# A change to a kernel

A Trainium2 kernel in Tile. Each change is traced through the code before it is run; then its result is given, and at the end why.

## The inputs

From the reference program:

~~~python
D_MODEL = 4096
BATCH = 1
SEQ = 256
DEPTH = 1
A_KDIM = 128
A_VDIM = 128
A_WIDTH = D_MODEL // 2
A_HEADS = A_WIDTH // A_VDIM
A_KWIDTH = A_HEADS * A_KDIM
CHUNK = 64
B_HEAD_DIM = 128
B_WIDTH = D_MODEL // 2
B_HEADS = B_WIDTH // (2 * B_HEAD_DIM)
B_QK_WIDTH = B_HEADS * 2 * B_HEAD_DIM
Q_BLOCK = 128
NORM_EPS = 1e-6
SUBLN_EPS = 1e-5
NEG_INF = -1e30
kernel_name = "hgrn2_diffattn_gated_hybrid"
_drawn_inputs = setup_inputs
def setup_inputs(seed: int = 0) -> dict:
    key = jax.random.key(seed)
    ks = jax.random.split(key, 16)
    n_in = 2 * A_KWIDTH + 2 * A_WIDTH + 2 * B_QK_WIDTH + 2 * B_WIDTH + 2 * D_MODEL
    f32 = jnp.float32
    return {
        "x": jax.random.normal(ks[0], (BATCH, SEQ, D_MODEL), f32),
        "norm_w": 1.0 + 0.02 * jax.random.normal(ks[1], (DEPTH, D_MODEL), f32),
        "w_in": jax.random.normal(ks[2], (DEPTH, D_MODEL, n_in), f32) * D_MODEL ** -0.5,
        "lower_bound_table": 1.0 + 0.1 * jax.random.normal(ks[3], (DEPTH + 1, A_KWIDTH), f32),
        "hgrn_norm_w": 1.0 + 0.02 * jax.random.normal(ks[4], (DEPTH, A_VDIM), f32),
        "lambda_q1": 0.1 * jax.random.normal(ks[5], (DEPTH, B_HEAD_DIM), f32),
        "lambda_k1": 0.1 * jax.random.normal(ks[6], (DEPTH, B_HEAD_DIM), f32),
        "lambda_q2": 0.1 * jax.random.normal(ks[7], (DEPTH, B_HEAD_DIM), f32),
        "lambda_k2": 0.1 * jax.random.normal(ks[8], (DEPTH, B_HEAD_DIM), f32),
        "subln_w": 1.0 + 0.02 * jax.random.normal(ks[9], (DEPTH, 2 * B_HEAD_DIM), f32),
        "w_branch_a": jax.random.normal(ks[10], (DEPTH, A_WIDTH, D_MODEL), f32) * A_WIDTH ** -0.5,
        "w_branch_b": jax.random.normal(ks[11], (DEPTH, B_WIDTH, D_MODEL), f32) * B_WIDTH ** -0.5,
        "w_out": jax.random.normal(ks[12], (DEPTH, D_MODEL, D_MODEL), f32) * D_MODEL ** -0.5,
        "final_w": 1.0 + 0.02 * jax.random.normal(ks[13], (D_MODEL,), f32),
    }
def setup_inputs(seed=0):
    import zlib
    import numpy as np
    out = dict(_drawn_inputs(seed))
    spreads = {}
    factors = {'norm_w': 3.172,
     'hgrn_norm_w': 8.0,
     'lambda_q1': 2.817,
     'lambda_k2': 8.0,
     'subln_w': 8.0,
     'final_w': 2.882}
    for name, (base, spread) in spreads.items():
        noise = np.random.default_rng([zlib.crc32(name.encode()), seed]).standard_normal(out[name].shape)
        drawn = base * np.exp(spread * noise) if base else spread * noise
        out[name] = __import__('jax').numpy.asarray(drawn.astype(out[name].dtype))
    for name, factor in factors.items():
        out[name] = (out[name] * factor).astype(out[name].dtype)
    return out
~~~

## The kernel

This version passes the check below. Parts that the changes do not touch are left out, as marked.

~~~python
from collections import deque
from contextlib import ExitStack
import concourse.bass as bass
import concourse.tile as tile
from concourse import mybir
from concourse.masks import make_identity
from concourse._compat import with_exitstack
F32 = mybir.dt.float32
F32R = mybir.dt.float32r
AF = mybir.ActivationFunctionType
ALU = mybir.AluOpType
AX = mybir.AxisListType
PSUM = bass.MemoryType.PSUM
DRAM = bass.MemoryType.DRAM
P = 128
D = 4096
S = 256
KT = D // P
CHUNK = 64
NCH = S // CHUNK
# ... lines 21 to 25 left out
NORM_EPS = 1e-6
SUBLN_EPS = 1e-5
NEG = -1e30
LAM_INIT = 0.2
SCALE = 128 ** -0.5
PIECE = 2048
LOAD_AHEAD = 3
# ... lines 33 to 39 stand in the diff
    nc = tc.nc
    act, dve, pool, pe = nc.scalar, nc.vector, nc.gpsimd, nc.tensor
    const = ctx.enter_context(tc.tile_pool(name="const", bufs=1))
    uy = ctx.enter_context(tc.tile_pool(name="uy", bufs=8))
# ... lines 44 to 52 stand in the diff
    warm = const.tile([P, 1], F32, name="warm")
    dve.memset(warm, 0.0)
    act.activation(warm, warm, AF.Copy)
    idle = const.tile([P, 512], mybir.dt.bfloat16, name="idle")
    dve.memset(idle, 0.0)
    ps_idle = acc.tile([P, 512], F32, name="ps_idle", tag="acc")
    for _ in range(10):
        pe.matmul(ps_idle, idle[:, :P], idle, start=True, stop=True)
    nw_sb = const.tile([P, KT], F32, name="nw_sb")
    pool.dma_start(nw_sb, nw)
    ident = const.tile([P, P], F32, name="ident")
    make_identity(nc, ident)
    ones = const.tile([P, P], F32, name="ones")
    pool.memset(ones, 1.0)
    eps_a = const.tile([P, 1], F32, name="eps_a")
    pool.memset(eps_a, NORM_EPS)
    eps_b = const.tile([P, 1], F32, name="eps_b")
    pool.memset(eps_b, SUBLN_EPS)
# ... lines 71 to 81 stand in the diff
                t = wraw.tile([P, PIECE], F32, name="w", tag="w")
                self.raw[i] = t
                self.loaded += 1
                if i > 1:
                    m = HALF if i < HEAD else PIECE
                    for c in range(0, PIECE, m):
# ... lines 88 to 118 stand in the diff
        q.dma_start(t[:, k : k + n], xT[:, 4 * c + k : 4 * c + k + n, :])
    def split_u(c, t, ut, ks=range(4)):
        for k in ks:
            kt = 4 * c + k
            act.activation(ut[:, k, 0, :], t[:, k, :], AF.Copy, scale=nw_sb[:, kt : kt + 1])
            dve.scalar_tensor_tensor(
                ut[:, k, 1, :], t[:, k, :], nw_sb[:, kt : kt + 1], f32(ut[:, k, 0, :]),
                op0=ALU.mult, op1=ALU.subtract,
            )
    rstd = const.tile([P, 2], F32, name="rstd")
    rstd_bc = const.tile([P, S], F32, name="rstd_bc")
    ssq_x = const.tile([P, 2, 4], F32, name="ssq_x")
    def x_square(i, t):
        r, c = i // 4, i % 4
        nc.sync.dma_start(t, x[r * P : (r + 1) * P, c * 1024 : (c + 1) * 1024])
        act.activation(t, t, AF.Square, accum_out=ssq_x[:, r, c : c + 1])
    def x_rstd():
        ms = const.tile([P, 2], F32, name="ms")
        dve.tensor_reduce(ms, ssq_x, axis=AX.X, op=ALU.add)
        act.activation(ms, ms, AF.Sqrt, scale=1.0 / D, bias=eps_a)
        dve.reciprocal(rstd, ms)
        for t in range(2):
            dve.tensor_scalar(rstd_bc[:, t * P : (t + 1) * P], ident, rstd[:, t : t + 1], None, op0=ALU.mult)
    def x_rstd_bc():
        ps = mx.tile([P, 512], F32, name="ps_r", tag="mx")
        pe.matmul(ps[:, :S], ones, rstd_bc, start=True, stop=True)
        act.activation(rstd_bc, ps[:, :S], AF.Copy)
    todo = deque()
    def step():
        if todo:
            f = todo.popleft()
            if f is not None:
                f()
    def mm_stat(ps, wh, wl, ut, k, first, last):
        pe.matmul(ps, wh, ut[:, k].rearrange("p a s -> p (a s)"), start=first, stop=False)
        pe.matmul(ps[:, :S], wl, ut[:, k, 0, :], start=False, stop=last)
    def sum_halves(ps, dst=None):
        t = gp.tile([P, S], F32, name="half", tag="gt")
        act.activation(t, ps[:, S:], AF.Copy)
        dst = t if dst is None else dst
        dve.tensor_tensor(dst, ps[:, :S], t, op=ALU.add)
        return dst
    def scaled(ps, dst):
# ... lines 162 to 177 stand in the diff
    def stat_unit(m, done):
        st = {}
        def fn(n, hi, lo):
            if n == 0:
                st["ps"] = acc.tile([P, 512], F32, name="ps_s", tag="acc")
            for k in range(8):
                kt = 8 * n + k
                mm_stat(st["ps"], hi[:, k * P : (k + 1) * P], lo[:, k * P : (k + 1) * P],
                        u[kt // 4], kt % 4, kt == 0, kt == KT - 1)
            if n == 3:
                done(st["ps"])
        add([w_stat[m, 0], w_stat[m, 1]], fn)
    def kout_unit(b, done, pre=None):
        st = {}
        def fn(n, hi, lo):
            if n == 0:
                st["ps"] = [acc.tile([P, 512], F32, name=f"ps_k{j}", tag="acc") for j in range(4)]
            if pre:
                pre(n)
            for j in range(4):
                for k in range(2):
                    o = k * 512 + j * P
                    kt = 2 * n + k
                    mm_stat(st["ps"][j], hi[:, o : o + P], lo[:, o : o + P], u[kt // 4], kt % 4, kt == 0, kt == KT - 1)
            if n == 15:
                for j in range(4):
                    done(j, st["ps"][j])
        add([w_mov[b, n] for n in range(8)], fn)
    def mov_mm(ps, ut, k, wh, wl, first, last, ts=(0, 1)):
        for t in ts:
            uh = ut[:, k, 0, t * P : (t + 1) * P]
            ul = ut[:, k, 1, t * P : (t + 1) * P]
            pe.matmul(ps[t], uh, wh, start=first, stop=False)
            pe.matmul(ps[t], uh, wl, start=False, stop=False)
            pe.matmul(ps[t], ul, wh, start=False, stop=last)
    def mov_unit(srcs, src_tiles, done, start=None):
        st = {}
        def fn(n, hi, lo):
            if n == 0:
                st["ps"] = [acc.tile([P, 512], F32, name=f"ps_m{t}", tag="acc") for t in range(2)]
                if start:
                    start(st)
            for k in range(2):
                kt = 2 * n + k
                mov_mm(st["ps"], src_tiles[kt // 4], kt % 4, hi[:, k * 512 : (k + 1) * 512],
                       lo[:, k * 512 : (k + 1) * 512], kt == 0, kt == KT - 1)
# ... lines 224 to 261 stand in the diff
    slw_sb = const.tile([P, 2], F32, name="slw_sb")
    nlam = const.tile([P, 1], F32, name="nlam")
    cmask = const.tile([P, S], F32, name="cmask")
    o_dram = [dram.tile([P, 4, S], F32, name=f"o_dram{g}") for g in range(8)]
    g_dram = [[dram.tile([P, 512], F32, name=f"g_dram{b}_{t}") for t in range(2)] for b in range(16)]
    def tables():
        t2 = const.tile([P, 2, A_HEADS], F32, name="t2")
# ... lines 269 to 275 left out
        for r in range(2):
            dve.tensor_tensor(t2[:, r, :], t2[:, r, :], mxt, op=ALU.subtract)
        act.activation(t2, t2, AF.Exp)
        dve.tensor_tensor(mxt, t2[:, 0, :], t2[:, 1, :], op=ALU.add)
        dve.reciprocal(mxt, mxt)
        dve.tensor_tensor(lb, t2[:, 0, :], mxt, op=ALU.mult)
        dve.tensor_scalar(oml, lb, -1.0, 1.0, op0=ALU.mult, op1=ALU.add)
        pr = const.tile([P, 2], F32, name="pr")
        dve.tensor_tensor(pr, lv[:, 0:2], lv[:, 2:4], op=ALU.mult)
        ps = mx.tile([P, 512], F32, name="ps_l", tag="mx")
        pe.matmul(ps[:, 0:2], ones, pr, start=True, stop=True)
        act.activation(pr, ps[:, 0:2], AF.Exp)
        dve.tensor_tensor(nlam, pr[:, 1:2], pr[:, 0:1], op=ALU.subtract)
        dve.tensor_scalar(nlam, nlam, LAM_INIT, None, op0=ALU.subtract)
        dve.tensor_scalar(slw_sb, slw_sb, 1.0 - LAM_INIT, None, op0=ALU.mult)
        pool.memset(cmask, 1.0)
        pool.memset(cmask.rearrange("p (c s) -> p c s", s=CHUNK)[:, :, 0:1], 0.0)
    with tc.tile_pool(name="tmp", bufs=1) as tmp:
        dist = tmp.tile([P, S], F32, name="dist")
        def big(tag):
            return tmp.tile([P, 4, S], F32, name=tag, tag=tag)
# ... lines 297 to 300 left out
        def rows(t):
            return fl(t).rearrange("p (t c) -> p t c", t=2)
        def finish(T, seg, eps, scale, slot):
            n = 1024 // seg
            o, sq, g = T["o"], T["sq"], T["g"]
            def stats():
                ss = tmp.tile([P, n], F32, name="ss", tag="ss", bufs=2)
                dve.tensor_reduce(ss, fl(sq).rearrange("p (n c) -> p n c", c=seg), axis=AX.X, op=ALU.add)
                act.activation(ss, ss, AF.Sqrt, scale=1.0 / seg, bias=eps)
                dve.reciprocal(ss, ss)
                T["ss"] = ss
            def gate():
                sg = big("sg")
                act.activation(fl(sg), fl(g), AF.Sigmoid)
                pool.tensor_tensor(fl(sg), fl(sg), fl(g), op=ALU.mult)
                T["silu"] = sg
            def apply():
                o3 = fl(o).rearrange("p (n c) -> p n c", c=seg)
                dve.tensor_tensor(o3, o3, T["ss"].unsqueeze(2).to_broadcast([P, n, seg]), op=ALU.mult)
                dve.tensor_tensor(fl(o), fl(o), fl(T["silu"]), op=ALU.mult)
            def turn():
                oT = big("oT")
                for tb in range(2):
                    ps = mx.tile([P, 4, P], F32, name="ps_t", tag="mx")
                    for j in range(4):
                        pe.transpose(ps[:, j], rows(o)[:, tb, j * P : (j + 1) * P], ident)
                    c = slice(tb * P, (tb + 1) * P)
                    if len(scale) == 1:
                        act.activation(oT[:, :, c], ps, AF.Copy, scale=scale[0])
                    else:
                        for i in range(2):
                            act.activation(oT[:, i::2, c], ps[:, i::2], AF.Copy, scale=scale[i])
                pool.dma_start(o_dram[slot], oT)
            return [gate, stats, apply, turn]
        def rows_done(T, k, then):
            def d(st):
                t = T[k] = big(k)
                for i in range(2):
                    act.activation(rows(t)[:, i], st["ps"][i], AF.Copy, scale=rstd[:, i : i + 1])
                todo.extend(then)
            return d
        def hgrn_group(g):
# ... lines 343 to 345 left out
            heads = slice(g * HPG, (g + 1) * HPG)
            def chunks(t):
                return t.rearrange("p h (c s) -> p h c s", s=CHUNK)
            def s1a():
                z, sg = T["z"], big("sg")
                act.activation(fl(sg), fl(z), AF.Sigmoid)
                act.activation(fl(z), fl(z), AF.Sigmoid, scale=-1.0)
# ... lines 353 to 397 left out
            def pv(tb):
                def f():
# ... lines 400 to 408 left out
                    pf = ps.rearrange("p h c -> p (h c)")
# ... lines 410 to 434 left out
            if g == 0:
# ... lines 436 to 442 left out
                for k in range(2):
                    load_x(1, xt[1], 2 * k, 2)
                    stream.load_part(1, 1024 * k, 1024)
                load_x(2, xt[2])
                split_u(0, xt.pop(0), u[0])
            for j in range(HPG):
                stat_unit(g * HPG + j, q_done(j))
            mov_unit([w_mov[12 + g, n] for n in range(8)], u, rows_done(T, "g", []))
            mov_unit([w_mov[4 + g, n] for n in range(8)], u, rows_done(T, "v", [pv(0), pv(1), end]))
        def attn_group(g):
            T = {}
            T["q"], T["k"] = big("q"), big("z")
            def soft(hh):
                def f():
                    H = g * BHPG + hh
                    q, k = T["q"], T["k"]
                    bias = tmp.tile([P, S], F32, name="bias", tag="bias")
                    slope = 2.0 ** (-8.0 * (H + 1.0) / B_HEADS)
                    dve.tensor_scalar(bias, dist, -slope, None, op0=ALU.mult)
                    pool.affine_select(bias[:, P:S], bias[:, P:S], pattern=[[-1, P]], base=0,
                                       channel_multiplier=1, compare_op=ALU.is_ge, fill=NEG)
                    e0 = tmp.tile([P, 2, P], F32, name="e0", tag=f"e0{hh}")
                    e1 = tmp.tile([P, 2, S], F32, name="e1", tag=f"e1{hh}")
                    for qb, e in ((0, e0), (1, e1)):
                        n = P * (qb + 1)
                        ps = mx.tile([P, 512], F32, name="ps_s2", tag="mx")
# ... lines 469 to 472 left out
                        bb = bias[:, S - n : S]
                        for i in range(2):
                            dve.scalar_tensor_tensor(e[:, i], p3[:, i], SCALE, bb, op0=ALU.mult, op1=ALU.add)
                        nm = tmp.tile([P, 2], F32, name="nm", tag="nm", bufs=4)
                        sm = tmp.tile([P, 2], F32, name="sm", tag="sm", bufs=4)
                        dve.tensor_reduce(nm, e, axis=AX.X, op=ALU.max, negate=True)
                        for i in range(2):
                            act.activation(e[:, i], e[:, i], AF.Exp, bias=nm[:, i : i + 1], accum_out=sm[:, i : i + 1])
                        dve.reciprocal(sm, sm)
                        dve.tensor_tensor(sm[:, 1:2], sm[:, 1:2], nlam, op=ALU.mult)
                        dve.tensor_scalar(e[:, 1], e[:, 1], sm[:, 1:2], None, op0=ALU.mult)
                        dve.scalar_tensor_tensor(e[:, 0], e[:, 0], sm[:, 0:1], e[:, 1], op0=ALU.mult, op1=ALU.add)
                    T["e", hh] = (e0, e1)
                return f
            def transp(hh):
                def f():
                    e0, e1 = T["e", hh]
                    ps = mx.tile([P, 512], F32, name="ps_at", tag="mx")
                    pe.transpose(ps[:, 0:P], e0[:, 0, :], ident)
                    pe.transpose(ps[:, P:S], e1[:, 0, 0:P], ident)
                    pe.transpose(ps[:, S : S + P], e1[:, 0, P:S], ident)
                    aT = tmp.tile([P, 3 * P], F32, name="aT", tag=f"aT{hh}")
                    act.activation(aT, ps[:, : 3 * P], AF.Copy)
                    T["aT", hh] = aT
                return f
            def pv(hh):
                def f():
                    if hh == 0:
                        T["o"], T["sq"] = big("o"), big("sq")
                    aT, v = T["aT", hh], rows(T["v"])
                    c = slice(hh * 256, (hh + 1) * 256)
                    ps = mx.tile([P, 2, 256], F32, name="ps_pv", tag="mx")
                    pe.matmul(ps[:, 0], aT[:, 0:P], v[:, 0, c], start=True, stop=True)
                    pe.matmul(ps[:, 1], aT[:, P:S], v[:, 0, c], start=True, stop=False)
                    pe.matmul(ps[:, 1], aT[:, S : S + P], v[:, 1, c], start=False, stop=True)
                    act.activation(rows(T["o"])[:, :, c], ps, AF.Copy)
                    act.activation(rows(T["sq"])[:, :, c], ps, AF.Square)
                return f
            def end():
                todo.extend(finish(T, 256, eps_b, [slw_sb[:, 0:1], slw_sb[:, 1:2]], 4 + g))
            def q_done(j):
                return lambda ps: scaled(ps, T["q"][:, j])
            def k_done(j):
                def d(ps):
                    scaled(ps, T["k"][:, j])
                    if j == 3:
                        todo.extend([soft(0), soft(1), transp(0), transp(1)])
# ... lines 520 to 524 left out
            mov_unit([w_mov[16 + g, n] for n in range(8)], u, rows_done(T, "g", []))
            mov_unit([w_mov[8 + g, n] for n in range(8)], u, rows_done(T, "v", [pv(0), pv(1), end]))
        pool.iota(dist, pattern=[[-1, S]], base=P, channel_multiplier=1, allow_small_or_imprecise_dtypes=True)
        XTAG = ("o", "sq", "g", "oT")
        xt = {c: big(XTAG[c]) for c in range(3)}
        todo.extend([None, None, tables, None])
        todo.extend([lambda i=i: x_square(i, big(XTAG[i % 2])) for i in range(8)])
        todo.extend([x_rstd, x_rstd_bc])
        for g in range(A_GROUPS):
            hgrn_group(g)
            run()
# ... lines 536 to 666 stand in the diff
    return w.reshape(k // 2048, 16, P, n // P, P).transpose(3, 0, 2, 1, 4).reshape(n // P, k // 2048, P, PIECE)
def _mov(w):
    k, n = w.shape
    return w.reshape(k // 512, 4, P, n // 512, 512).transpose(3, 0, 2, 1, 4).reshape(n // 512, k // 512, P, PIECE)
def _wide(w):
    k, n = w.shape
    w = w.reshape(k // 256, 2, P, n // 1024, 2, 512).transpose(3, 0, 2, 1, 4, 5).reshape(n // 1024, k // 256, P, 4, 512)
    return w[:, :, :, [1, 0, 2, 3]].reshape(n // 1024, k // 256, P, PIECE)
def kernel(x, norm_w, w_in, lower_bound_table, hgrn_norm_w, lambda_q1, lambda_k1,
           lambda_q2, lambda_k2, subln_w, w_branch_a, w_branch_b, w_out, final_w):
# ... lines 677 to 679 left out
    a = {n: np.asarray(v) for n, v in dict(
        x=x, norm_w=norm_w, w_in=w_in, lbt=lower_bound_table, hnw=hgrn_norm_w, lq1=lambda_q1, lk1=lambda_k1,
        lq2=lambda_q2, lk2=lambda_k2, slw=subln_w, wa=w_branch_a, wb=w_branch_b, wo=w_out, fw=final_w).items()}
    w = a["w_in"][0]
    c = [0, 2048, 4096, 6144, 8192, 10240, 12288, 14336, 16384, 20480, 24576]
    aq, af, ai, ag, bq, bk, bv, bg, ga, gb = (w[:, c[i] : c[i + 1]] for i in range(10))
    ins = {
        "xT": a["x"][0].T.reshape(KT, P, S).transpose(1, 0, 2),
        "x": a["x"][0],
        "nw": a["norm_w"][0].reshape(KT, P).T,
        "w_stat": np.concatenate([_stat(t) for t in (aq, bq, bk)]),
# ... lines 691 to 697 stand in the diff
        "slw": a["slw"].reshape(2, P).T,
        "fw": a["fw"],
    }
    ins = {n: np.ascontiguousarray(v) for n, v in ins.items()}
    nc = bacc.Bacc("TRN2", target_bir_lowering=False, num_devices=1)
    aps = [nc.dram_tensor(f"in_{n}", v.shape, mybir.dt.from_np(v.dtype), kind="ExternalInput").ap() for n, v in ins.items()]
    o = nc.dram_tensor("out_0", _OUT, F32, kind="ExternalOutput").ap()
    with tile.TileContext(nc) as tc:
        trunk_kernel(tc, *aps, o)
    r = run_bass_kernel_spmd(nc, [{f"in_{n}": v for n, v in ins.items()}], core_ids=[0])
    return r.results[0]["out_0"].reshape(1, S, D)
~~~

## The check

Each version is built for the chip and then run in the instruction-level simulator with its race detector on. The run must end, and the outputs must be finite and agree with the reference within bounds. A version can fail by a data race, a semaphore race, a deadlock, NaN or inf, wrong values, a read of memory that it has not written, or a refusal by the build. The simulator fills memory that was never written with NaN and refuses most reads of bytes that still belong to an earlier tile. Tile gives a tile its slot at its first write; tiles of one tag take their slots in the order in which the code first writes them, while other ready work may be reordered; a deadlock over slots is found when the kernel is built.

## Change 1, to the kernel above

~~~diff
--- before.py
+++ after.py
@@ -33,7 +33,6 @@
 HALF = PIECE // 2
 SPLIT_AHEAD = 3
 HEAD = 4
-KEEP = 10
 AHEAD = 100
 @with_exitstack
 def trunk_kernel(ctx, tc, xT, x, nw, w_stat, w_mov, w_gate, w_branch, w_out, lbt, hnw, lamv, slw, fw, out):
@@ -44,9 +43,10 @@
     wraw = ctx.enter_context(tc.tile_pool(name="wraw", bufs=3))
     whi = ctx.enter_context(tc.tile_pool(name="whi", bufs=4))
     wlo = ctx.enter_context(tc.tile_pool(name="wlo", bufs=4))
-    gp = ctx.enter_context(tc.tile_pool(name="gp", bufs=4))
-    acc = ctx.enter_context(tc.tile_pool(name="acc", bufs=4, space=PSUM))
-    mx = ctx.enter_context(tc.tile_pool(name="mx", bufs=4, space=PSUM))
+    gp = ctx.enter_context(tc.tile_pool(name="gp", bufs=6))
+    early = ctx.enter_context(ExitStack())
+    acc = early.enter_context(tc.tile_pool(name="acc", bufs=4, space=PSUM))
+    mx = early.enter_context(tc.tile_pool(name="mx", bufs=4, space=PSUM))
     dram = ctx.enter_context(tc.tile_pool(name="dram", bufs=1, space=DRAM))
     def f32(ap):
         return ap.bitcast(F32)
@@ -71,11 +71,22 @@
     class Stream:
         def __init__(self):
             self.src = []
+            self.kind = []
+            self.chunks = []
+            self.first = []
             self.raw = {}
             self.split = {}
-            self.keep = {}
             self.loaded = 0
             self.done = 0
+            self.ring = [(whi, wlo)]
+            self.at = 0
+            self.ahead = SPLIT_AHEAD
+        def append(self, src, kind):
+            i = len(self.src)
+            self.src.append(src)
+            self.kind.append(kind)
+            self.first.append(len(self.chunks))
+            self.chunks.extend((i, c) for c in range(4 if kind == "S" else 2))
         def load_to(self, n):
             while self.loaded < min(n, len(self.src)):
                 i = self.loaded
@@ -88,31 +99,45 @@
                         self.load_part(i, c, m)
         def load_part(self, i, c, n):
             nc.sync.dma_start(self.raw[i][:, c : c + n], self.src[i][:, c : c + n])
+        def tiles(self):
+            a, b = self.ring[self.at % len(self.ring)]
+            self.at += 1
+            hi = a.tile([P, HALF], F32R, name="hi", tag="hi")
+            lo = b.tile([P, HALF], F32R, name="lo", tag="lo")
+            return hi, lo
+        def sums(self, i):
+            w = self.raw[i]
+            t = self.raw[i, "T"] = self.tp.tile([P, 1536], F32, name="wt", tag="wt")
+            dve.tensor_tensor(w[:, 0:512], w[:, 0:512], w[:, 512:1024], op=ALU.add)
+            dve.tensor_tensor(t[:, 0:512], w[:, 0:512], w[:, 1536:2048], op=ALU.subtract)
+            dve.tensor_tensor(
+                t[:, 512:1536].rearrange("p (a c) -> p a c", a=2), w[:, 512:1536].rearrange("p (a c) -> p a c", a=2),
+                t[:, 0:512].unsqueeze(1).to_broadcast([P, 2, 512]), op=ALU.subtract,
+            )
         def split_to(self, n):
-            while self.done < min(n, 2 * len(self.src)):
-                i = self.done
-                self.load_to(i // 2 + 1)
-                t = self.raw[i // 2]
-                if i % 2:
-                    del self.raw[i // 2]
-                t = t[:, (i % 2) * HALF : (i % 2 + 1) * HALF]
-                if i in self.keep:
-                    hi, lo = self.keep.pop(i)
-                else:
-                    hi = whi.tile([P, HALF], F32R, name="hi", tag="hi")
-                    lo = wlo.tile([P, HALF], F32R, name="lo", tag="lo")
-                m = HALF // 2 if i < HEAD else HALF
+            while self.done < min(n, len(self.chunks)):
+                i, c = self.chunks[self.done]
+                self.load_to(i + 1)
+                hi, lo = self.tiles()
                 with tc.high_priority(AHEAD):
-                    for c in range(0, HALF, m):
-                        act.activation(hi[:, c : c + m], t[:, c : c + m], AF.Copy)
-                        dve.tensor_tensor(lo[:, c : c + m], t[:, c : c + m], f32(hi[:, c : c + m]), op=ALU.subtract)
-                self.split[i] = (hi, lo)
+                    if self.kind[i] == "S" and c == 0:
+                        self.sums(i)
+                    t = self.raw[i] if c < 2 else self.raw[i, "T"]
+                    o = (c % 2) * HALF
+                    w = HALF if c < 3 else 512
+                    m = HALF // 2 if i < HEAD // 2 else w
+                    for k in range(0, w, m):
+                        act.activation(hi[:, k : k + m], t[:, o + k : o + k + m], AF.Copy)
+                        dve.tensor_tensor(lo[:, k : k + m], t[:, o + k : o + k + m], f32(hi[:, k : k + m]), op=ALU.subtract)
+                if c == (3 if self.kind[i] == "S" else 1):
+                    del self.raw[i]
+                    self.raw.pop((i, "T"), None)
+                self.split[self.done] = (hi, lo)
                 self.done += 1
         def take(self, i):
-            self.split_to(2 * i + SPLIT_AHEAD)
-            yield self.split.pop(2 * i)
-            self.split_to(2 * i + 1 + SPLIT_AHEAD)
-            yield self.split.pop(2 * i + 1)
+            for n in range(self.first[i], self.first[i] + (4 if self.kind[i] == "S" else 2)):
+                self.split_to(n + self.ahead)
+                yield self.split.pop(n)
     stream = Stream()
     u = [uy.tile([P, 4, 2, S], F32R, name="u", tag="uy") for _ in range(8)]
     def load_x(c, t, k=0, n=4, q=nc.sync):
@@ -162,16 +187,18 @@
         t = sum_halves(ps)
         dve.tensor_tensor(dst, t, rstd_bc, op=ALU.mult)
     plan = []
-    def add(srcs, fn):
+    def add(srcs, fn, kinds=None, post=None):
         for n, s in enumerate(srcs):
-            stream.src.append(s)
-            plan.append((n, fn))
+            stream.append(s, kinds[n] if kinds else "P")
+            plan.append((n, fn, kinds, post))
     def run():
         for i in range(run.at, len(plan)):
-            n, fn = plan[i]
+            n, fn, kinds, post = plan[i]
             stream.load_to(i + LOAD_AHEAD)
             for r, (hi, lo) in enumerate(stream.take(i)):
-                fn(2 * n + r, hi, lo)
+                fn((n, r) if kinds else 2 * n + r, hi, lo)
+            if post:
+                post(n)
             step()
         run.at = len(plan)
     run.at = 0
@@ -224,38 +251,123 @@
             if n == 15:
                 done(st)
         add(srcs, fn)
-    def wide_unit(srcs, src_tiles, done):
-        st = {}
-        last = 2 * len(srcs) - 1
-        def cols(r, n):
-            c = n if r % 2 else 1 - n
-            return slice(c * 512, (c + 1) * 512)
+    ORDER = (("P1", "p5"), (0, 1), ("P6", "P7"), (2,))
+    def block(t, n):
+        return 2 * t + n
+    def wide_unit(srcs, kinds, pf, sf, bank, final, post=None, tail=1, kt0=0):
+        last = len(srcs) - 1
+        left = {}
+        for kind in kinds:
+            for b in (("P1", "p5", "P6", "P7", 0, 1, 2) if kind == "S" else (0, 0, 1, 1, 2, 2, 3, 3)):
+                left[b] = left.get(b, 0) + 3
+        mixed = "S" in kinds
+        ps, sb, held, todo_b = {}, {}, {}, []
+        def mm(b, uh, ul, wh, wl):
+            if b not in ps:
+                ps[b] = bank(b)
+                first = True
+            else:
+                first = False
+            for a, w in ((uh, wh), (uh, wl), (ul, wh)):
+                left[b] -= 1
+                pe.matmul(ps[b], a, w, start=first, stop=left[b] == 0)
+                first = False
+            if left[b] == 0:
+                todo_b.append(b)
+                with tc.high_priority(AHEAD):
+                    flush()
+        def flush():
+            while True:
+                for b in todo_b:
+                    if b in (0, 1, 2, 3) and mixed and ("c", b) not in sb:
+                        continue
+                    break
+                else:
+                    return
+                todo_b.remove(b)
+                evict(b)
+        def evict(b):
+            if b in (0, 1, 2, 3):
+                final(b // 2, b % 2, ps[b], sb.get(("c", b)))
+                return
+            t = sb[b] = gp.tile([P, 512], F32, name="ut", tag="gt")
+            if b == "P1":
+                act.activation(t, ps[b], AF.Copy)
+                sb["c", 0] = t
+            elif b == "p5":
+                act.activation(t, ps[b], AF.Copy)
+            elif b == "P6":
+                dve.tensor_tensor(t, ps[b], sb["P1"], op=ALU.add)
+            else:
+                dve.tensor_tensor(t, ps[b], sb["P6"], op=ALU.add)
+                sb["c", 2] = t
+                dve.tensor_tensor(sb["P6"], sb["p5"], sb["P6"], op=ALU.subtract)
+                sb["c", 1] = sb["P6"]
+                dve.tensor_tensor(sb["p5"], sb["p5"], t, op=ALU.subtract)
+                sb["c", 3] = sb["p5"]
+        def plain(n, c, hi, lo, blocks):
+            kt = kt0 + 2 * n + c
+            for t, m in blocks:
+                o = 512 * (m if c else 1 - m)
+                uh, ul = (pf[kt // 4][:, kt % 4, a, t * P : (t + 1) * P] for a in range(2))
+                mm(block(t, m), uh, ul, hi[:, o : o + 512], lo[:, o : o + 512])
         def fn(r, hi, lo):
-            if r == 0:
-                st["ps"] = [[acc.tile([P, 512], F32, name="ps_w", tag="acc") for _ in range(2)] for _ in range(2)]
-            ps = st["ps"]
-            if r < last - 1:
-                for n in range(2):
-                    c = cols(r, n)
-                    mov_mm([ps[t][n] for t in range(2)], src_tiles[r // 4], r % 4, hi[:, c], lo[:, c], r == 0, False)
+            n, c = r
+            if kinds[n] == "S":
+                for i, b in enumerate(ORDER[c]):
+                    t = {"P1": (0, 0), 0: (0, 1), 2: (1, 1)}.get(b)
+                    if t:
+                        kt = kt0 + 2 * n + t[1]
+                        uh, ul = (pf[kt // 4][:, kt % 4, a, t[0] * P : (t[0] + 1) * P] for a in range(2))
+                    else:
+                        s = {"p5": 0, "P6": 1, "P7": 2, 1: 3}[b]
+                        uh, ul = (sf[n][:, s, a, :] for a in range(2))
+                    i = {0: 1 - i}.get(c, i)
+                    mm(b, uh, ul, hi[:, i * 512 : (i + 1) * 512], lo[:, i * 512 : (i + 1) * 512])
                 return
-            st[r] = hi, lo
-            if r < last:
+            if n <= last - tail:
+                plain(n, c, hi, lo, [(0, 0), (0, 1), (1, 0), (1, 1)])
                 return
-            for n in range(2):
-                for t in range(2):
-                    for k in (last - 1, last):
-                        hi, lo = st[k]
-                        c = cols(k, n)
-                        mov_mm({t: ps[t][n]}, src_tiles[k // 4], k % 4, hi[:, c], lo[:, c], False, k == last, (t,))
-                    done(t, n, ps[t][n])
-        add(srcs, fn)
-    def gate_unit(q):
-        def done(t, n, ps):
-            g = gp.tile([P, 512], F32, name="gt", tag="gt")
-            act.activation(g, ps, AF.Sigmoid, scale=rstd[:, t : t + 1])
+            held[r] = hi, lo
+            if n < last or c == 0:
+                return
+            for blocks in ([[(t, m)] for t in range(2) for m in range(2)] if tail == 1
+                           else [[(t, m) for m in range(2)] for t in range(2)]):
+                for (k, c2), w in held.items():
+                    plain(k, c2, *w, blocks)
+        add(srcs, fn, kinds, post)
+    PLAIN = ["P"] * 16
+    def mix(n, s):
+        return ["S" if i in s else "P" for i in range(n)]
+    def gate_unit(q, kinds, sf, bank, scale=None, post=None):
+        def final(t, n, ps, g):
+            if g is None:
+                g = gp.tile([P, 512], F32, name="gt", tag="gt")
+                act.activation(g, ps, AF.Sigmoid, scale=rstd[:, t : t + 1] if scale else 1.0)
+            else:
+                dve.tensor_tensor(g, ps, g, op=ALU.add)
+                act.activation(g, g, AF.Sigmoid)
             pool.dma_start(g_dram[2 * q + n][t], g)
-        wide_unit([w_gate[q, n] for n in range(16)], u, done)
+        wide_unit([w_gate[q, n] for n in range(16)], kinds, u, sf, bank, final, post)
+    def s_form(pool_, f):
+        s = gp.tile([P, 4, P], F32, name="s", tag="gt")
+        a11, a21, a12, a22 = (f[:, k, t * P : (t + 1) * P] for k in range(2) for t in range(2))
+        dve.tensor_tensor(s[:, 0], a21, a22, op=ALU.add)
+        dve.tensor_tensor(s[:, 1], s[:, 0], a11, op=ALU.subtract)
+        dve.tensor_tensor(s[:, 2], a21, a11, op=ALU.subtract)
+        dve.tensor_tensor(s[:, 3], a12, s[:, 1], op=ALU.subtract)
+        t = pool_.tile([P, 4, 2, P], F32R, name="sf", tag="sf")
+        act.activation(t[:, :, 0, :], s, AF.Copy)
+        dve.tensor_tensor(t[:, :, 1, :], s, f32(t[:, :, 0, :]), op=ALU.subtract)
+        return t
+    def p_form(ut, k, f):
+        act.activation(ut[:, k : k + 2, 0, :], f, AF.Copy)
+        dve.tensor_tensor(ut[:, k : k + 2, 1, :], f, f32(ut[:, k : k + 2, 0, :]), op=ALU.subtract)
+    def joined(n):
+        f = gp.tile([P, 2, S], F32, name="f", tag="gt")
+        t, k = u[n // 2], 2 * (n % 2)
+        dve.tensor_tensor(f, f32(t[:, k : k + 2, 0, :]), f32(t[:, k : k + 2, 1, :]), op=ALU.add)
+        return f
     lb = const.tile([P, A_HEADS], F32, name="lb")
     oml = const.tile([P, A_HEADS], F32, name="oml")
     hnw_sb = const.tile([P, 1], F32, name="hnw_sb")
@@ -536,131 +648,188 @@
         for g in range(4):
             attn_group(g)
             run()
-        gate_unit(0)
+        def norm(n):
+            f = joined(n)
+            dve.tensor_tensor(f, f, rstd_bc.unsqueeze(1).to_broadcast([P, 2, S]), op=ALU.mult)
+            p_form(u[n // 2], 2 * (n % 2), f)
+        gate_unit(0, PLAIN, None, lambda b: acc.tile([P, 512], F32, name="ps_w", tag="acc"), scale=True, post=norm)
         run()
         while todo:
             step()
-    with tc.tile_pool(name="op", bufs=1) as op:
-        oh = [op.tile([P, 4, 2, S], F32R, name=f"oh{g}") for g in range(8)]
-        def o_load(g, a):
-            t = op.tile([P, 2, S], F32, name="ol", tag="gl", bufs=4)
-            nc.sync.dma_start(t, o_dram[g][:, 2 * a : 2 * a + 2])
-            return t
-        def o_split(g, a, t):
-            c = slice(2 * a, 2 * a + 2)
-            act.activation(oh[g][:, c, 0, :], t, AF.Copy)
-            dve.tensor_tensor(oh[g][:, c, 1, :], t, f32(oh[g][:, c, 0, :]), op=ALU.subtract)
-        ol = {}
-        for g in range(8):
-            for a in range(2):
-                todo.extend([lambda i=(g, a): ol.update({i: o_load(*i)}), None, None, lambda i=(g, a): o_split(*i, ol.pop(i))])
-        for q in range(1, 8):
-            gate_unit(q)
-        y = []
-        def branch_unit(q):
-            rows, g = {}, {}
-            def g_load(br):
-                for n in range(2):
-                    for t in range(2):
-                        gl = g[t, n] = op.tile([P, 512], F32, name="gl", tag="gl", bufs=4)
-                        nc.sync.dma_start(gl, g_dram[8 * br + 2 * q + n][t])
-            def a_done(t, n, ps):
-                r = rows[t, n] = gp.tile([P, 512], F32, name="yr", tag="gt")
-                dve.tensor_tensor(r, ps, g[t, n], op=ALU.mult)
-            def b_done(t, n, ps):
-                r, gl = rows[t, n], g[t, n]
-                dve.tensor_tensor(gl, ps, gl, op=ALU.mult)
-                dve.tensor_tensor(r, r, gl, op=ALU.add)
-                todo.append(lambda: turn(t, n))
-            def turn(t, n):
-                if t == 0:
-                    y.append(uy.tile([P, 4, 2, S], F32R, name="y", tag="uy"))
-                yt = y[2 * q + n]
-                ps = mx.tile([P, 4, P], F32, name="ps_y", tag="mx")
-                for j in range(4):
-                    pe.transpose(ps[:, j], rows[t, n][:, j * P : (j + 1) * P], ident)
-                c = slice(t * P, (t + 1) * P)
-                act.activation(yt[:, :, 0, c], ps, AF.Copy)
-                dve.tensor_tensor(yt[:, :, 1, c], ps, f32(yt[:, :, 0, c]), op=ALU.subtract)
-            todo.extend([lambda: g_load(0)] + [None] * 7 + [lambda: g_load(1)])
-            wide_unit([w_branch[0, q, n] for n in range(8)], oh[:4], a_done)
-            wide_unit([w_branch[1, q, n] for n in range(8)], oh[4:], b_done)
-        for q in range(4):
-            run()
-            branch_unit(q)
-        run()
-    with tc.tile_pool(name="hp", bufs=1) as hp:
-        hbuf = hp.tile([P, 2, D], F32, name="hbuf")
-        ssq = hp.tile([P, 2, 8], F32, name="ssq_h")
-        before = hp.tile([P, 2], F32, name="before")
-        def block_io(b):
-            c = slice(b * 512, (b + 1) * 512)
-            xr = hp.tile([P, 2, 512], F32, name="xr", tag="xr", bufs=2)
-            pool.dma_start(xr, x[:, c].rearrange("(t p) c -> p t c", p=P))
-            fwt = hp.tile([P, 512], F32, name="fwt", tag="fwt", bufs=2)
-            pool.dma_start(fwt, fw[None, c].to_broadcast([P, 512]))
-            return xr, fwt
-        def h_done(b, io, t, ps):
-            xr, fwt = io
-            hs = hbuf[:, t, b * 512 : (b + 1) * 512]
-            dve.tensor_tensor(hs, ps, xr[:, t], op=ALU.add)
-            act.activation(xr[:, t], hs, AF.Square, accum_out=ssq[:, t, b : b + 1])
-            pool.tensor_tensor(hs, hs, fwt, op=ALU.mult)
-        def out_rows(t):
-            r = hp.tile([P, 1], F32, name="r_h", tag="r_h", bufs=2)
-            act.activation(r, ssq[:, t, 7:8], AF.Sqrt, scale=1.0 / D, bias=before[:, t : t + 1])
-            dve.reciprocal(r, r)
-            c = 0
-            for n, on_act in ((512, 0), (512, 1), (1024, 0), (1024, 1), (1024, 0)):
-                hs = hbuf[:, t, c : c + n]
-                if on_act:
-                    act.activation(hs, hs, AF.Copy, scale=r)
-                else:
-                    dve.tensor_scalar(hs, hs, r, None, op0=ALU.mult)
-                nc.sync.dma_start(out[t * P : (t + 1) * P, c : c + n], hs)
-                c += n
-        def out_unit(b):
-            def start(st):
-                st["io"] = block_io(b)
-            def done(st):
+    early.close()
+    psb = ctx.enter_context(tc.tile_pool(name="psb", bufs=1, space=PSUM))
+    whi2 = ctx.enter_context(tc.tile_pool(name="whi2", bufs=3))
+    wlo2 = ctx.enter_context(tc.tile_pool(name="wlo2", bufs=3))
+    stream.tp = ctx.enter_context(tc.tile_pool(name="wt", bufs=1))
+    sp = ctx.enter_context(tc.tile_pool(name="sp", bufs=8))
+    op = ctx.enter_context(tc.tile_pool(name="op", bufs=4))
+    stream.ring = [(whi, wlo)] * 4 + [(whi2, wlo2)] * 3
+    stream.ahead = 5
+    def bank(b, names=(0, 1, 2, 3, "P1", "p5", "P6", "P7")):
+        return psb.tile([P, 512], F32, name="ps_w", tag=f"b{names.index(b)}")
+    def bank2(b):
+        return bank(("P1", "p5", "P6", "P7")[b])
+    SPLIT = (0, 2, 4, 6, 8, 10, 12, 14)
+    us = {}
+    def u_sums(n):
+        if n in SPLIT:
+            us[n] = s_form(sp, joined(n))
+    oh, ol = [], {}
+    def o_load(n):
+        t = ol[n] = gp.tile([P, 2, S], F32, name="ol", tag="gt")
+        nc.sync.dma_start(t, o_dram[n // 2][:, 2 * (n % 2) : 2 * (n % 2) + 2])
+    def o_split(n):
+        if n % 2 == 0:
+            oh.append(uy.tile([P, 4, 2, S], F32R, name="oh", tag="uy"))
+        p_form(oh[n // 2], 2 * (n % 2), ol.pop(n))
+    def o_next(n):
+        if n % 2:
+            o_load(n - 1)
+            o_load(n)
+        if n > 1 and n % 2 == 0:
+            o_split(n - 2)
+            o_split(n - 1)
+    def o_end():
+        o_split(14)
+        o_split(15)
+    gate_unit(1, PLAIN, None, bank, post=u_sums)
+    for q in range(2, 7):
+        gate_unit(q, mix(16, SPLIT), us, bank)
+    gate_unit(7, PLAIN, None, bank, post=o_next)
+    y, ys, yl = [], {}, {}
+    y_dram = [dram.tile([P, 4, S], F32, name=f"y_dram{b}") for b in range(8)]
+    def y_load(n):
+        t = yl[n] = gp.tile([P, 2, S], F32, name="yl", tag="gt")
+        pool.dma_start(t, y_dram[n // 2][:, 2 * (n % 2) : 2 * (n % 2) + 2])
+    def y_split(n):
+        if n % 2 == 0:
+            y.append(uy.tile([P, 4, 2, S], F32R, name="y", tag="uy"))
+        f = yl.pop(n)
+        p_form(y[n // 2], 2 * (n % 2), f)
+        if n in Y_SPLIT:
+            ys[n] = s_form(sp, f)
+    Y_SPLIT = (0, 2, 4, 6, 8, 10, 12)
+    def y_next(n):
+        if n > 0:
+            y_split(n - 1)
+        y_load(n)
+    def branch_unit(q):
+        rows, g = {}, {}
+        def g_load(br):
+            for n in range(2):
                 for t in range(2):
-                    h_done(b, st["io"], t, st["ps"][t])
-            mov_unit([w_out[b, n] for n in range(8)], y, done, start)
-        def last_unit(b):
-            st = {"kept": []}
-            def mms(t, n, hi, lo):
-                for k in range(2):
-                    kt = 2 * n + k
-                    mov_mm(st["ps"], y[kt // 4], kt % 4, hi[:, k * 512 : (k + 1) * 512],
-                           lo[:, k * 512 : (k + 1) * 512], kt == 0, kt == KT - 1, t)
-            def fn(n, hi, lo):
+                    gl = g[t, n] = op.tile([P, 512], F32, name="gl", tag=("fw", "xr")[n], bufs=2)
+                    nc.sync.dma_start(gl, g_dram[8 * br + 2 * q + n][t])
+        def a_final(t, n, ps, _):
+            if n == 0:
+                r = sp.tile([P, 2, 512], F32, name="rows", tag="sf")
+                rows[t, 0], rows[t, 1] = r[:, 0], r[:, 1]
+            dve.tensor_tensor(rows[t, n], ps, g[t, n], op=ALU.mult)
+        def b_final(t, n, ps, _):
+            r, gl = rows[t, n], g[t, n]
+            dve.tensor_tensor(gl, ps, gl, op=ALU.mult)
+            dve.tensor_tensor(r, r, gl, op=ALU.add)
+            todo.append(lambda: turn(t, n))
+        def turn(t, n):
+            ps = psb.tile([P, 4, P], F32, name="ps_y", tag=f"b{2 * t + n}")
+            for j in range(4):
+                pe.transpose(ps[:, j], rows[t, n][:, j * P : (j + 1) * P], ident)
+            yt = gp.tile([P, 4, P], F32, name="yt", tag="gt")
+            act.activation(yt, ps, AF.Copy)
+            pool.dma_start(y_dram[2 * q + n][:, :, t * P : (t + 1) * P], yt)
+        def post(n):
+            if n == 0:
+                g_load(0)
+                if q == 0:
+                    o_end()
+        def post_b(n):
+            if n == 0:
+                g_load(1)
+            if q == 3:
+                y_next(n)
+        wide_unit([w_branch[0, q, n] for n in range(8)], PLAIN[:8], oh, None, bank2, a_final, post)
+        wide_unit([w_branch[1, q, n] for n in range(8)], PLAIN[:8], oh, None, bank, b_final, post_b, kt0=16)
+    for q in range(4):
+        branch_unit(q)
+    hp = ctx.enter_context(tc.tile_pool(name="hp", bufs=1))
+    ssq = hp.tile([P, 2, 8], F32, name="ssq_h")
+    before = hp.tile([P, 2], F32, name="before")
+    h_dram = [dram.tile([P, 2, 2, 512], F32, name=f"h_dram{b}") for b in range(3)]
+    hb = {}
+    last_rows = {}
+    def out_rows(t):
+        r = hp.tile([P, 1], F32, name="r_h", tag="r_h", bufs=2)
+        dve.tensor_reduce(r, ssq[:, t, 6:8], axis=AX.X, op=ALU.add)
+        act.activation(r, r, AF.Sqrt, scale=1.0 / D, bias=before[:, t : t + 1])
+        dve.reciprocal(r, r)
+        parts = [(3072, last_rows[t, 0], 0), (3584, last_rows[t, 1], 1)]
+        parts += [(1024 * q, hb[q][:, t * 1024 : (t + 1) * 1024], q % 2) for q in range(3)]
+        for c, hs, on_act in parts:
+            if on_act:
+                act.activation(hs, hs, AF.Copy, scale=r)
+            else:
+                dve.tensor_scalar(hs, hs, r, None, op0=ALU.mult)
+            nc.sync.dma_start(out[t * P : (t + 1) * P, c : c + hs.shape[1]], hs)
+    def out_unit(q):
+        xr, fwt = {}, {}
+        def io(n):
+            for m in range(2):
+                b = 2 * q + m
+                c = slice(b * 512, (b + 1) * 512)
+                fwt[m] = op.tile([P, 512], F32, name="fwt", tag="fw", bufs=2)
+                pool.dma_start(fwt[m], fw[None, c].to_broadcast([P, 512]))
+        def io_x(t):
+            for m in range(2):
+                b = 2 * q + m
+                xr[t, m] = op.tile([P, 512], F32, name="xr", tag="xr", bufs=2)
+                nc.sync.dma_start(xr[t, m], x[t * P : (t + 1) * P, b * 512 : (b + 1) * 512])
+        def final(t, n, ps, tile_):
+            b = 2 * q + n
+            xt = xr[t, n]
+            if tile_ is None:
+                tile_ = gp.tile([P, 512], F32, name="h", tag="gt")
+                dve.tensor_tensor(tile_, ps, xt, op=ALU.add)
+            else:
+                dve.tensor_tensor(tile_, ps, tile_, op=ALU.add)
+                dve.tensor_tensor(tile_, tile_, xt, op=ALU.add)
+            act.activation(xt, tile_, AF.Square, accum_out=ssq[:, t, b : b + 1])
+            dve.tensor_tensor(tile_, tile_, fwt[n], op=ALU.mult)
+            if q < 3:
+                pool.dma_start(h_dram[q][:, t, n], tile_)
+            else:
+                last_rows[t, n] = tile_
+                if n == 1:
+                    out_rows(t)
+            if t == 0 and n == 1:
+                io_x(1)
+        def post(n):
+            if n == 10:
+                io(n)
+                io_x(0)
+            if q == 0:
                 if n == 0:
-                    st["ps"] = [acc.tile([P, 512], F32, name=f"ps_m{t}", tag="acc") for t in range(2)]
-                    st["io"] = block_io(b)
-                if n == 4:
-                    dve.tensor_reduce(before, ssq[:, :, 0:7], axis=AX.X, op=ALU.add)
+                    y_split(7)
+                if n < 4:
+                    y_load(8 + n)
+                if 0 < n < 5:
+                    y_split(7 + n)
+                if 6 <= n < 10:
+                    y_load(6 + n)
+                if 6 < n < 11:
+                    y_split(5 + n)
+            if q == 3:
+                if n in (2, 4, 6):
+                    i = n // 2 - 1
+                    hb[i] = uy.tile([P, 2048], F32, name="hb", tag="uy")
+                    pool.dma_start(hb[i], h_dram[i].rearrange("p t n c -> p (t n c)"))
+                if n == 9:
+                    dve.tensor_reduce(before, ssq[:, :, 0:6], axis=AX.X, op=ALU.add)
                     dve.tensor_scalar(before, before, 1.0 / D, NORM_EPS, op0=ALU.mult, op1=ALU.add)
-                if n < KEEP:
-                    mms((0, 1), n, hi, lo)
-                    return
-                mms((0,), n, hi, lo)
-                st["kept"].append((n, hi, lo))
-                if n < 15:
-                    return
-                h_done(b, st["io"], 0, st["ps"][0])
-                out_rows(0)
-                for a in st["kept"]:
-                    mms((1,), *a)
-                h_done(b, st["io"], 1, st["ps"][1])
-                out_rows(1)
-            i = 2 * len(stream.src)
-            for n in range(KEEP, 12):
-                stream.keep[i + n] = (hp.tile([P, HALF], F32R, name=f"khi{n}"), hp.tile([P, HALF], F32R, name=f"klo{n}"))
-            add([w_out[b, n] for n in range(8)], fn)
-        for b in range(7):
-            out_unit(b)
-        last_unit(7)
-        run()
+        kinds = PLAIN if q == 0 else mix(16, Y_SPLIT)
+        wide_unit([w_out[q, n] for n in range(16)], kinds, y, ys, bank, final, post, 3 if q == 3 else 1)
+    for q in range(4):
+        out_unit(q)
+    run()
 _OUT = (S, D)
 def _stat(w):
     k, n = w.shape
@@ -691,7 +860,7 @@
         "w_mov": np.concatenate([_mov(t) for t in (af, ai, bv, ag, bg)]),
         "w_gate": np.concatenate([_wide(ga), _wide(gb)]),
         "w_branch": np.stack([_wide(a["wa"][0]), _wide(a["wb"][0])]),
-        "w_out": _mov(a["wo"][0]),
+        "w_out": _wide(a["wo"][0]),
         "lbt": a["lbt"].reshape(2, A_HEADS, P).transpose(2, 0, 1),
         "hnw": a["hnw"].reshape(P, 1),
         "lamv": np.concatenate([a[n] for n in ("lq1", "lq2", "lk1", "lk2")]).T,
~~~

### Trace

1. Hunks, in order.
 - `KEEP` is removed.
 - `gp` grows from 4 to 6. `acc` and `mx` move under `early`.
 - `Stream` gains kinds and chunks, `sums` with tag `wt`, and a ring of hi/lo pools.
 - `add`/`run` gain kinds and `post`.
 - `wide_unit` is rewritten with up to eight PSUM blocks and seven-product sums. `s_form`, `p_form` and `joined` are new.
 - `gate_unit(0)` normalises `u` in place.
 - `early.close()` is followed by `psb` (tags b0..b7), `whi2`, `wlo2`, `wt`, `sp` and `op`.
 - `oh`, `y` and `hb` share tag `uy`.
 - Branch rows go through `y_dram`, and out rows through `h_dram`.
 - `w_out` uses `_wide`.

2. Piece layout and sums. `_wide` orders the quarters as B12, B11, B21, B22. `sums` makes w0 = B11+B12 and t0 = B11+B12-B22, then B22-B12 and B21-B11-B12+B22. Chunk 3 takes o = 1024 and w = 512, which is the last third of `wt`. With `ORDER` and the flip at c = 0, P1 gets B11 and p5 gets w0. Blocks 0 and 1 get B21 and B22, P6 and P7 get t0 and B22-B12, and block 2 gets the fourth sum.

3. Are the products right? `s_form` gives s0 = A21+A22, s1 = s0-A11, s2 = A21-A11, s3 = A12-s1.
 - C12 = p5-P6-P1+s3·B22. The (A21+A22)B22 terms cancel, leaving A11B12+A12B22.
 - C21 = P1+P6+P7+A22·(B21+B22-B11-B12) = A21B11+A22B21.
 - C22 = p5-(P1+P6+P7) = A21B12+A22B22.
 - C11 = P1+A12B21.

 `evict` forms exactly these: P6 is overwritten with p5-P6 before p5 is overwritten with p5-t, and each read precedes its overwrite. The values hold.

4. Start flags and counts. A fresh bank gets start=True on its first matmul only. Each S piece adds 3 to seven banks and each P piece adds 6 to four. Every block has its own bank, so the first-matmul clear over the whole bank, which the Trainium skill's PSUM page describes, hits no other group.

5. Stream slots. At chunk n, the split runs to chunk n+4. The ring of 7 therefore asks for the slot of chunk n-3. With tail 1 the oldest held chunk at the last one, L, is L-1. With tail 3, chunks L-5..L are held and the last tile needed is L, which takes the slot of L-7. No wait closes on itself. For `wraw`, piece i+2 takes the slot of i-1, whose splits are already done. `wt` has one slot and S pieces are never adjacent.

6. `gate_unit(0)` with `norm`: the post of piece n rewrites the kt pair 2n, 2n+1 after its matmuls. Piece 15 holds both chunks, but its post runs after `fn((15,1))`. The gate 0 outputs use `rstd` as scale; later gates use 1.0 on normalised `u`. This agrees.

7. SBUF space, late phase. In KiB: uy 64, wraw 24, whi+wlo 32, gp 12, whi2+wlo2 24, wt 6, sp 32, op 8 (two tags, 2 slots, 2 KiB). That is 202 KiB = 206848 bytes. The const tiles, padded to 32 bytes, come to about 4900 (three 1024s, two 512s, small ones; a few sit in left-out lines). `hp` adds about 160. The total is near 211900 against about 212,800, so it fits narrowly. `psb` is 8 tags at 2 KiB, all eight banks.

8. `uy` handover from u to oh. oh[j] is first written at post n = 2j+2 of gate 7, after pieces 2j and 2j+1, the last readers of u[j]. oh[7] comes in `o_end`, after piece 15. `gp` then carries ol 14 and 15 beside four gate tiles, six in all. Closed.

9. Banks of the branch units. Branch 0 uses `bank2`, tags b4..b7. Branch 1 uses `bank`, tags b0..b3. Its `b_final` appends `turn(t, n)`, which allocates `psb.tile(..., tag=f"b{2 * t + n}")`, again b0..b3 with one slot each. Four turns are queued inside `fn((7, 1))`. `step()` after that piece runs turn(0,0), and pieces 0, 1 and 2 of the next unit run the other three. For q = 0, 1, 2 the next unit is branch 0 of q+1, on b4..b7, so the turns get their banks.

10. What follows for q = 3? The next unit is `out_unit(0)`, called with `bank`. Its blocks are 0..3, so its tags are b0..b3. At piece 0, `n <= last - tail` is 0 <= 14, and `plain` issues all four blocks. The four `ps_w` tiles of b0..b3 are thus first written in piece 0, before the step that runs turn(0,1). Only turn(0,0) came earlier. turn(0,1) then wants b1, turn(1,0) b2 and turn(1,1) b3, each behind a `ps_w` of `out_unit(0)`.

11. When are those `ps_w` tiles released? `left[b]` starts at 16·6 = 96 and reaches 0 only in the held matmuls of piece 15, after which `final` reads the bank. Piece 15 reads kt 30 and 31, which is y[7]. y[7] is filled by `y_split(14)` and `y_split(15)` from `y_load`, which reads `y_dram[7]` at posts 8 and 9. `y_dram[2 * q + n]` with q = 3, n = 1 is written by turn(0,1) and turn(1,1). These are traced before the loads, so the loads wait for them.

12. The ring for b1: turn(0,1)'s transposes wait for the slot of `ps_w` b1; that tile waits for its last matmul; the matmul waits for y[7]; y[7] waits for `y_dram[7]`; and `y_dram[7]` waits for turn(0,1). Could the scheduler put turn(0,1) first? Tiles of one tag are first written in code order, and b1 of `out_unit(0)` comes first. Could another drain run the turns sooner? `while todo: step()` stands only before `early.close()`, and the final `run()` takes one step per piece. The ring stays closed. turn(1,0) similarly blocks y_dram[6], needed by pieces 12 and 13.

13. Remaining places. `hb` takes `uy` slots of the y tiles of pieces already finished in q = 3: at n = 2, 4, 6 it replaces y[0], y[1], y[2]. `rows` in `sp` recycle after the us tiles of gate 6. Neither is met before the ring in step 12.

14. Forecast: the arithmetic, counts and space hold. The bank tags of the last three turns collide with those of `out_unit(0)` in an order that makes each wait on the other, on every schedule. The build should report a deadlock over slots.

Verdict before the run: it deadlocks (chance of passing: 5 in 100).

### Result

The version deadlocked.

~~~text
DeadlockException: Deadlock detected!
Tile xr_19649 (needed by I-19650, InstDMACopy from kernel.py::785) is waiting for a slot of tag 'xr' (without tag= or offset=, a tile's tag is its name) of pool 'op' (bufs=2); all of that tag's slots are held by xr_19471, xr_19473.
Tile fwt_20111 (needed by I-20112, InstDMACopy from kernel.py::780) is waiting for a slot of tag 'fw' of pool 'op' (bufs=2); all of that tag's slots are held by fwt_19467, fwt_19469.
Tile ps_y_19047 (needed by I-19048, InstMatmult from kernel.py::736) is waiting for a slot of tag 'b1' of pool 'psb' (bufs=1); all of that tag's slots are held by ps_w_19015.
Tile ps_y_19102 (needed by I-19103, InstMatmult from kernel.py::736) is waiting for a slot of tag 'b2' of pool 'psb' (bufs=1); all of that tag's slots are held by ps_w_19019.
Tile ps_y_19148 (needed by I-19149, InstMatmult from kernel.py::736) is waiting for a slot of tag 'b3' of pool 'psb' (bufs=1); all of that tag's slots are held by ps_w_19023.
Tile hi_19451 (needed by I-19453, InstActivation from kernel.py::130) is waiting for a slot of tag 'hi' (without tag= or offset=, a tile's tag is its name) of pool 'whi' (bufs=4); all of that tag's slots are held by hi_19311, hi_19327, hi_19358, hi_19374.
Tile w_19545 (needed by I-19546, InstDMACopy from kernel.py::101) is waiting for a slot of tag 'w' (without tag= or offset=, a tile's tag is its name) of pool 'wraw' (bufs=3); all of that tag's slots are held by w_19433, w_19477, w_19511.
Tile hi_19529 (needed by I-19531, InstActivation from kernel.py::130) is waiting for a slot of tag 'hi' (without tag= or offset=, a tile's tag is its name) of pool 'whi2' (bufs=3); all of that tag's slots are held by hi_19396, hi_19412, hi_19435.
If the tiles on a line above must be live at the same time, raise bufs= for their tag or give some of them another tag.
  line 874, in kernel: with tile.TileContext(nc) as tc:
~~~

## Trying a fix

Steps 10 to 12 already found this: `ps_y_19047`, `ps_y_19102` and `ps_y_19148` wait for b1, b2 and b3 of `psb`, held by `ps_w_19015`, `ps_w_19019` and `ps_w_19023`. Moving the plain `out_unit(0)` to `bank2`, as the branch 0 units already are, frees those tags for the turns.

~~~diff
--- before.py
+++ after.py
@@ -827,5 +827,5 @@
                     dve.tensor_scalar(before, before, 1.0 / D, NORM_EPS, op0=ALU.mult, op1=ALU.add)
         kinds = PLAIN if q == 0 else mix(16, Y_SPLIT)
-        wide_unit([w_out[q, n] for n in range(16)], kinds, y, ys, bank, final, post, 3 if q == 3 else 1)
+        wide_unit([w_out[q, n] for n in range(16)], kinds, y, ys, bank if q else bank2, final, post, 3 if q == 3 else 1)
     for q in range(4):
         out_unit(q)
~~~

`out_unit(0)` is all P pieces, so its blocks 0 to 3 fit b4 to b7, which branch 0 of q = 3 has finished with. The turns get b1 to b3 by piece 2, before `y_load(12)` at post 6. `out_unit(1)` takes b4 to b7 only after the finals of unit 0. In `sp`, four ys and two rows rise to at most eight tiles. No space is added. A hidden fault in the narrow SBUF total or in values remains possible. Chance of passing: 80 in 100.

The patched version passed the check.

The run confirms that the build orders the turns and that the outputs agree; the patched version was not run on a chip. The patch cures the fault. It gives up an overlap: the first matmuls of `out_unit(1)`, into P1 and p5 on b4 and b5, now wait for the finals of `out_unit(0)` there. The printed code shows no other unit that takes the tags of queued turns. No run tested the hunks separately.

## Why change 1 failed

A slot is given at first write, in code order within a tag, so a turn queued earlier but run later comes behind the next unit's tile. The rule comes from the stated check, and both runs agree with it. Before the change, transposes and accumulators drew on separate pools, `mx` and `acc`, with four slots each, so no turn waited for an output bank.

The build stops while the instructions are being ordered, so no program exists and nothing reaches a chip.

The trace in hindsight. The forecast was right, by the real cause. Step 10 decided it, and steps 11 and 12 closed the ring. Their counts hold on recounting: 96 matmuls per block, pieces 14 and 15 on y[7], loads 14 and 15 at posts 8 and 9.

One remark is false. Step 13 says that neither `hb` nor `rows` is met before the ring, but `a_final` first writes the `rows` tiles of `sp` in `branch_unit(0)` to `branch_unit(3)`, all before `out_unit(0)`. The slip changes nothing in the forecast, since each of those slots comes from a `us` tile last read in gate 6 or from `rows` of an earlier branch unit.

Step 7 rested partly on left-out const lines. The patched version passes with the same pools, which settles that the space suffices. Its pass also bears out, for this check, the seven-product arithmetic, the stream slots and the `uy` handovers of steps 3, 5, 8 and 13.

To carry over. When deferred work allocates from single-slot PSUM tags shared with the main loop, check at each unit boundary how many deferred calls run before the next unit first writes those tags, and whether that unit needs their results before it can free the banks.
